# A change to a kernel

A Trainium2 kernel in Tile for eight cores. Each change is traced through the code before it is run; then its result is given, and at the end why.

## The inputs

From the reference program:

~~~python
D_MODEL = 1024
BATCH = 1
SEQ = 1024
DEPTH = 1
MIX_WIDTH = D_MODEL
HEAD_DIM = 64
A_WIDTH = MIX_WIDTH // 2
B_WIDTH = MIX_WIDTH - A_WIDTH
A_GROUPS = A_WIDTH // HEAD_DIM
A_GROUP_DIM = A_WIDTH // A_GROUPS
B_HEADS = B_WIDTH // HEAD_DIM
CHUNK = 128
Q_BLOCK = 128
D_FF = ((8 * D_MODEL // 3 + 255) // 256) * 256
COL_A_U = 0
COL_A_V = COL_A_U + A_WIDTH
COL_B_Q = COL_A_V + A_WIDTH
COL_B_K = COL_B_Q + B_WIDTH
COL_B_V = COL_B_K + B_WIDTH
COL_B_F = COL_B_V + B_WIDTH
IN_COLS = COL_B_F + B_HEADS
RMS_EPS = 1e-6
LN_EPS = 1e-5
kernel_name = "hymba_gmlp_fox_hybrid_block"
_first_inputs = setup_float32
_narrow_inputs = setup_float32
~~~

The reference program's inputs, by name, type and shape, before any split over the cores:

~~~text
x: bfloat16 [1, 1024, 1024]
pre_mix_gain: bfloat16 [1, 1024]
w_in: bfloat16 [1, 1024, 2568]
ln_v_gain: bfloat16 [1, 512]
ln_v_bias: bfloat16 [1, 512]
w_spatial: bfloat16 [1, 8, 128, 128]
b_spatial: bfloat16 [1, 8, 128]
b_forget: bfloat16 [1, 8]
out_norm_a_gain: bfloat16 [1, 512]
out_norm_b_gain: bfloat16 [1, 512]
w_out: bfloat16 [1, 1024, 1024]
post_mix_gain: bfloat16 [1, 1024]
pre_ffn_gain: bfloat16 [1, 1024]
w_ffn_in: bfloat16 [1, 1024, 5632]
w_ffn_out: bfloat16 [1, 2816, 1024]
post_ffn_gain: bfloat16 [1, 1024]
~~~

## The kernel

This version passes the check below. Lines that stand in the diff are not repeated here, as marked.

~~~python
from concourse import mybir
# ... lines 2 to 7 stand in the diff
S = 1024
# ... lines 9 to 28 stand in the diff
         tc.sbuf_pool(name="wts", bufs=1) as wp, \
# ... lines 30 to 172 stand in the diff
        act.activation(ta[:], t[:], ACT.Abs)
        te = ap.tile([128, NB], F32, name="te")
        act.activation(te[:], ta[:], ACT.Exp, scale=-1.0)
        tl = ap.tile([128, NB], F32, name="tl")
        act.activation(tl[:], te[:], ACT.Ln, bias=1.0)
        lf = ap.tile([128, NB], F32, name="lf")
# ... lines 179 to 346 stand in the diff
~~~

## The check

Each version is built for the chip and then run in the instruction-level simulator with its race detector on. The run must end, and the outputs must be finite and agree with the reference within bounds. A version can fail by a data race, a semaphore race, a deadlock, NaN or inf, wrong values, a read of memory that it has not written, or a refusal by the build. The simulator fills memory that was never written with NaN and refuses most reads of bytes that still belong to an earlier tile. Tile gives a tile its slot at its first write; tiles of one tag take their slots in the order in which the code first writes them, while other ready work may be reordered; a deadlock over slots is found when the kernel is built.

## Change 1, to the kernel above

~~~diff
--- before.py
+++ after.py
@@ -2,6 +2,7 @@
 import concourse.bass as bass
 BF = mybir.dt.bfloat16
 F32 = mybir.dt.float32
+I32 = mybir.dt.int32
 ACT = mybir.ActivationFunctionType
 ALU = mybir.AluOpType
 AX = mybir.AxisListType
@@ -9,20 +10,29 @@
 D = 1024
 KT = 8
 DFF = 2816
+DSH = DFF // 8
 NB = 8
 GROUP = [list(range(8))]
 NEG = -1.0e30
+ALL8 = ("core_a", "core_b", "hbm")
+DT = [(0, 128), (128, 128), (256, 96)]
 def input_shard_spec():
-    return {}
+    return {
+        "x": (None, ALL8, None),
+        "w_spatial": (None, ALL8, None, None),
+        "b_spatial": (None, ALL8, None),
+        "ln_v_gain": (None, ALL8),
+        "ln_v_bias": (None, ALL8),
+        "b_forget": (None, ALL8),
+        "w_ffn_out": (None, ALL8, None),
+    }
 def kernel(tc, ins, outs):
     nc = tc.nc
     out = outs[0]
     sp = nc.sync
     pe, dve, act, pool = nc.tensor, nc.vector, nc.scalar, nc.gpsimd
-    pid = sp.partition_id()
     x_d = ins["x"][0]
     w_in = ins["w_in"][0]
-    w_out_d = ins["w_out"][0]
     w_fi = ins["w_ffn_in"][0]
     w_fo = ins["w_ffn_out"][0]
     with tc.sbuf_pool(name="const", bufs=1) as cp, \
@@ -30,143 +40,181 @@
          tc.sbuf_pool(name="act", bufs=1) as ap, \
          tc.sbuf_pool(name="work", bufs=2) as wk, \
          tc.psum_pool(name="ptp", bufs=2) as ptp, \
-         tc.psum_pool(name="pmm", bufs=4) as pmm, \
-         tc.psum_pool(name="pbig", bufs=1) as pbig:
-        wqk = wp.tile([128, KT, 2, 64], BF, name="wqk")
-        wrow = wp.tile([128, KT, 193], BF, name="wrow")
-        vecs = cp.tile([32, 128], BF, name="vecs")
-        sp.dma_start(out=vecs[0:8, :], in_=ins["pre_mix_gain"][0].rearrange("(k p) -> k p", p=128))
-        sp.dma_start(out=vecs[8:12, :], in_=ins["out_norm_a_gain"][0].rearrange("(k p) -> k p", p=128))
-        sp.dma_start(out=vecs[12:16, :], in_=ins["out_norm_b_gain"][0].rearrange("(k p) -> k p", p=128))
-        sp.dma_start(out=vecs[16:24, :], in_=ins["pre_ffn_gain"][0].rearrange("(k p) -> k p", p=128))
-        sp.dma_start(out=vecs[24:32, :], in_=ins["b_spatial"][0])
-        w5 = w_in[:, 0:2560].rearrange("(k p) (j h c) -> p k j h c", p=128, j=5, c=64)
+         tc.psum_pool(name="pmm", bufs=6) as pmm:
+        def mmt(name):
+            return pmm.tile([128, 512], F32, tag="mm", name=name)
+        def bcast(dst, src, stream=None, **kw):
+            with tc.collective(replica_groups=GROUP, shared_outs=[dst], sems=1, stream=stream) as cc:
+                inc = cc.remote_dma_broadcast_einops(dst, src, remote_sem=cc.sems[0], **kw)
+                cc.wait_inc(cc.sems[0], inc, acquire=[dst])
+        x_own = ap.tile([128, D], BF, name="x_own")
+        sp.dma_start(out=x_own[:], in_=x_d)
+        vecs = cp.tile([24, 128], BF, name="vecs")
+        act.dma_start(out=vecs[0:8, :], in_=ins["pre_mix_gain"][0].rearrange("(k p) -> k p", p=128))
+        act.dma_start(out=vecs[8:12, :], in_=ins["out_norm_a_gain"][0].rearrange("(k p) -> k p", p=128))
+        act.dma_start(out=vecs[12:16, :], in_=ins["out_norm_b_gain"][0].rearrange("(k p) -> k p", p=128))
+        act.dma_start(out=vecs[16:24, :], in_=ins["pre_ffn_gain"][0].rearrange("(k p) -> k p", p=128))
+        pid = sp.partition_id()
+        wall = wp.tile([128, KT, 321], BF, name="wall")
         def wslice(j):
             return w_in[:, bass.ds(pid * 64 + 512 * j, 64)].rearrange("(k p) c -> p k c", p=128)
         with nc.allow_non_contiguous_dma(reason="head slices"):
-            sp.dma_start(out=wqk[:, :, 0, :], in_=wslice(2))
-            sp.dma_start(out=wqk[:, :, 1, :], in_=wslice(3))
-            sp.dma_start(out=wrow[:, :, 0:64], in_=wslice(4))
-            sp.dma_start(out=wrow[:, :, 64:128], in_=wslice(0))
-            sp.dma_start(out=wrow[:, :, 128:192], in_=wslice(1))
-            sp.dma_start(out=wrow[:, :, 192:193], in_=w_in[:, bass.ds(pid + 2560, 1)].rearrange("(k p) c -> p k c", p=128))
+            for o, j in ((0, 2), (64, 3), (128, 0), (192, 1), (256, 4)):
+                sp.dma_start(out=wall[:, :, o:o + 64], in_=wslice(j))
+            sp.dma_start(out=wall[:, :, 320:321], in_=w_in[:, bass.ds(pid + 2560, 1)].rearrange("(k p) c -> p k c", p=128))
             bf_b = cp.tile([128, 1], BF, name="bf_b")
-            sp.dma_start(out=bf_b[:], in_=ins["b_forget"][:, bass.ds(pid, 1)].to_broadcast([128, 1]))
-        xs = []
-        for b in range(NB):
-            xt = ap.tile([128, D], BF, name=f"x{b}")
-            sp.dma_start(out=xt[:], in_=x_d[b * 128:(b + 1) * 128, :])
-            xs.append(xt)
-        xown = ap.tile([128, D], BF, name="xown")
-        sp.dma_start(out=xown[:], in_=x_d[bass.ds(pid * 128, 128), :])
-        wsp = wp.tile([128, 8, 128], BF, name="wsp")
-        sp.dma_start(out=wsp[:], in_=ins["w_spatial"][0].rearrange("g t s -> t g s"))
-        lng = cp.tile([128, 512], BF, name="lng")
-        sp.dma_start(out=lng[:], in_=ins["ln_v_gain"][:, :].to_broadcast([128, 512]))
-        lnb = cp.tile([128, 512], BF, name="lnb")
-        sp.dma_start(out=lnb[:], in_=ins["ln_v_bias"][:, :].to_broadcast([128, 512]))
+            sp.dma_start(out=bf_b[:], in_=ins["b_forget"][:, :].to_broadcast([128, 1]))
+            bsp = cp.tile([128, 1], BF, name="bsp")
+            sp.dma_start(out=bsp[:], in_=ins["b_spatial"][0].rearrange("o t -> t o"))
+        wsp = wp.tile([128, 128], BF, name="wsp")
+        sp.dma_start(out=wsp[:], in_=ins["w_spatial"][0, 0])
+        lng = cp.tile([128, 64], BF, name="lng")
+        sp.dma_start(out=lng[:], in_=ins["ln_v_gain"][:, :].to_broadcast([128, 64]))
+        lnb = cp.tile([128, 64], BF, name="lnb")
+        sp.dma_start(out=lnb[:], in_=ins["ln_v_bias"][:, :].to_broadcast([128, 64]))
         wo = wp.tile([128, KT, D], BF, name="wo")
-        sp.dma_start(out=wo[:], in_=w_out_d.rearrange("(k p) n -> p k n", p=128))
-        gpm = cp.tile([128, D], BF, name="gpm")
-        sp.dma_start(out=gpm[:], in_=ins["post_mix_gain"][:, :].to_broadcast([128, D]))
-        gpf = cp.tile([128, D], BF, name="gpf")
-        sp.dma_start(out=gpf[:], in_=ins["post_ffn_gain"][:, :].to_broadcast([128, D]))
-        CH = [(c * 512, min(512, DFF - c * 512)) for c in range(6)]
-        wfi_src = w_fi.rearrange("(k p) (u f) -> p k u f", p=128, u=2)
-        wfis = []
-        for c0, cn in CH:
-            w_ = wk.tile([128, KT, 2, 512], BF, tag="wfi", name="wfi", bufs=2)
+        sp.dma_start(out=wo[:], in_=ins["w_out"][0].rearrange("(k p) n -> p k n", p=128))
+        xr = ap.tile([64, 2, D], BF, name="xr")
+        sp.dma_start(out=xr[:], in_=x_d.rearrange("(h p) d -> p h d", h=2))
+        gpm = cp.tile([64, D], BF, name="gpm")
+        sp.dma_start(out=gpm[:], in_=ins["post_mix_gain"][:, :].to_broadcast([64, D]))
+        gpf = cp.tile([64, D], BF, name="gpf")
+        sp.dma_start(out=gpf[:], in_=ins["post_ffn_gain"][:, :].to_broadcast([64, D]))
+        wfi = wp.tile([128, KT, 2, DSH], BF, name="wfi")
+        with nc.allow_non_contiguous_dma(reason="dff slices"):
             for u in range(2):
-                sp.dma_start(out=w_[:, :, u, 0:cn], in_=wfi_src[:, :, u, c0:c0 + cn])
-            wfis.append(w_)
-        wfos = []
-        wfo_src = w_fo.rearrange("(k p) n -> p k n", p=128)
-        for k0 in range(0, 22, 4):
-            k1 = min(22, k0 + 4)
-            w_ = wk.tile([128, 4, D], BF, tag="wfo", name="wfo", bufs=2)
-            sp.dma_start(out=w_[:, 0:k1 - k0, :], in_=wfo_src[:, k0:k1, :])
-            wfos.append(w_)
+                sp.dma_start(out=wfi[:, :, u, :], in_=w_fi[:, bass.ds(pid * DSH + DFF * u, DSH)].rearrange("(k p) c -> p k c", p=128))
+        wfo = wp.tile([128, 3, D], BF, name="wfo")
+        sp.dma_start(out=wfo[:, 0:2, :], in_=w_fo[0:256, :].rearrange("(k p) n -> p k n", p=128))
+        sp.dma_start(out=wfo[0:96, 2, :], in_=w_fo[256:352, :])
         ident = cp.tile([128, 128], BF, name="ident")
         dve.memset(ident[:], 0.0)
         pool.affine_select(out=ident[:], in_=ident[:], compare_op=ALU.not_equal, fill=1.0, base=0,
                            pattern=[[-1, 128]], channel_multiplier=1)
-        identf = cp.tile([128, 128], F32, name="identf")
-        dve.tensor_copy(identf[:], ident[:])
-        mask = cp.tile([128, 128], BF, name="mask")
-        dve.memset(mask[:], 0.0)
-        pool.affine_select(out=mask[:], in_=mask[:], compare_op=ALU.is_ge, fill=NEG, base=0,
-                           pattern=[[-1, 128]], channel_multiplier=1)
+        pv = ptp.tile([128, 24], BF, tag="tp", name="pv")
+        pe.transpose(pv[:], vecs[:], ident[0:24, 0:24])
+        vT = cp.tile([128, 24], F32, name="vT")
+        dve.tensor_copy(vT[:], pv[:])
+        def rsqrt(dst, src, n, eps, shape):
+            a = wk.tile(shape, F32, tag="rs_a", name="rs_a")
+            dve.tensor_scalar(a[:], src, 1.0 / n, eps, op0=ALU.mult, op1=ALU.add)
+            yi = wk.tile(shape, I32, tag="rs_y", name="rs_y")
+            dve.tensor_scalar(yi[:], a[:].bitcast(I32), 1, None, op0=ALU.logical_shift_right)
+            dve.tensor_scalar(yi[:], yi[:], -1.0, float(0x5F3759DF), op0=ALU.mult, op1=ALU.add)
+            y = yi[:].bitcast(F32)
+            t = wk.tile(shape, F32, tag="rs_t", name="rs_t")
+            for it in range(3):
+                if shape[1] == 1:
+                    dve.scalar_tensor_tensor(t[:], y, a[:], y, op0=ALU.mult, op1=ALU.mult)
+                else:
+                    dve.tensor_tensor(t[:], y, y, op=ALU.mult)
+                    dve.tensor_tensor(t[:], t[:], a[:], op=ALU.mult)
+                dve.tensor_scalar(t[:], t[:], -0.5, 1.5, op0=ALU.mult, op1=ALU.add)
+                dve.tensor_tensor(dst if it == 2 else y, y, t[:], op=ALU.mult)
+        junk = wk.tile([128, 512], F32, tag="junk", name="junk", bufs=1)
+        junkv = wk.tile([128, 512], F32, tag="junkv", name="junkv", bufs=1)
+        s2 = wk.tile([128, 2], F32, tag="s2", name="s2")
+        act.activation(junk[:], x_own[:, 0:512], ACT.Square, accum_out=s2[:, 0:1])
+        dve.tensor_tensor_reduce(junkv[:], x_own[:, 512:1024], x_own[:, 512:1024], 1.0, 0.0, ALU.mult, ALU.add, s2[:, 1:2])
+        ss = wk.tile([128, 1], F32, tag="ss", name="ss")
+        dve.tensor_tensor(ss[:], s2[:, 0:1], s2[:, 1:2], op=ALU.add)
+        r = wk.tile([128, 1], F32, tag="r", name="r")
+        rsqrt(r[:], ss[:], D, 1e-6, [128, 1])
+        xn = ap.tile([128, D], BF, name="xn")
+        xTo = ap.tile([128, KT, 128], BF, name="xTo")
+        xTe = [ap.tile([128, 8, 4, 128], BF, name=f"xTe{h}") for h in range(2)]
+        for kh in range(2):
+            sl = slice(kh * 512, kh * 512 + 512)
+            dve.tensor_scalar(xn[:, sl], x_own[:, sl], r[:], None, op0=ALU.mult)
+            pt = ptp.tile([128, 4, 128], BF, tag="tp", name="pt")
+            for k in range(4):
+                pe.transpose(pt[:, k, :], xn[:, (kh * 4 + k) * 128:(kh * 4 + k + 1) * 128], ident[:])
+            if kh == 0:
+                dve.tensor_tensor(xTo[:, 0:4, :], pt[:], vT[:, 0:4].unsqueeze(2).to_broadcast([128, 4, 128]), op=ALU.mult)
+            else:
+                for k in range(4):
+                    act.activation(xTo[:, 4 + k, :], pt[:, k, :], ACT.Copy, scale=vT[:, 4 + k:5 + k])
+            bcast(xTe[kh][:], xTo[:, kh * 4:kh * 4 + 4, :], repeat="R p k f -> S p R k f")
+        qT = ap.tile([97, 2, 8, 64], BF, name="qT")
+        kT = ap.tile([97, S], BF, name="kT")
+        pool.memset(qT[64:97], 1.0)
+        pool.memset(kT[64:97, :], 0.0)
+        pool.memset(kT[96:97, :], 1.0)
+        va = ap.tile([128, NB, 65], BF, name="va")
+        pool.memset(va[:, :, 64:65], 1.0)
         maskT = cp.tile([128, 128], BF, name="maskT")
-        dve.memset(maskT[:], 0.0)
+        pool.memset(maskT[:], 0.0)
         pool.affine_select(out=maskT[:], in_=maskT[:], compare_op=ALU.is_ge, fill=NEG, base=0,
                            pattern=[[1, 128]], channel_multiplier=-1)
+        maskS = []
+        for h in range(2):
+            ms = cp.tile([128, 256], BF, name=f"ms{h}")
+            m2 = wk.tile([128, 256], BF, tag="m2", name="m2")
+            pool.memset(ms[:], 0.0)
+            pool.memset(m2[:], 0.0)
+            pool.affine_select(out=ms[:], in_=ms[:], compare_op=ALU.is_ge, fill=NEG, base=h * 64,
+                               pattern=[[-1, 256]], channel_multiplier=1)
+            pool.affine_select(out=m2[:], in_=m2[:], compare_op=ALU.is_ge, fill=NEG, base=h * 64 + 64,
+                               pattern=[[-1, 256]], channel_multiplier=1)
+            pool.tensor_copy(ms[64:128, :], m2[64:128, :])
+            maskS.append(ms)
         triu = cp.tile([128, 128], F32, name="triu")
-        dve.memset(triu[:], 1.0)
+        pool.memset(triu[:], 1.0)
         pool.affine_select(out=triu[:], in_=triu[:], compare_op=ALU.is_ge, fill=0.0, base=0,
                            pattern=[[1, 128]], channel_multiplier=-1)
         onesf = cp.tile([128, 128], F32, name="onesf")
-        dve.memset(onesf[:], 1.0)
-        mhalf = cp.tile([128, 1], F32, name="mhalf")
-        dve.memset(mhalf[:], -0.5)
-        def rsqrt(dst, ss, n, eps):
-            t = wk.tile([128, 1], F32, tag="rs_t", name="rs_t")
-            dve.tensor_scalar(t[:], ss, 1.0 / n, eps, op0=ALU.mult, op1=ALU.add)
-            pool.tensor_tensor(dst, t[:], mhalf[:], op=ALU.pow)
-        pv = ptp.tile([128, 32], BF, tag="tp", name="pv")
-        pe.transpose(pv[:], vecs[:], ident[0:32, 0:32])
-        vT = cp.tile([128, 32], F32, name="vT")
-        dve.tensor_copy(vT[:], pv[:])
-        for k in range(KT):
-            dve.tensor_scalar(wqk[:, k], wqk[:, k], vT[:, k:k + 1], None, op0=ALU.mult)
-            dve.tensor_scalar(wrow[:, k, :], wrow[:, k, :], vT[:, k:k + 1], None, op0=ALU.mult)
-        for g in range(8):
-            pool.affine_select(out=wsp[:, g, :], in_=wsp[:, g, :], compare_op=ALU.is_ge, fill=0.0, base=0,
-                               pattern=[[-1, 128]], channel_multiplier=1)
-        wspT = wp.tile([128, 8, 128], BF, name="wspT")
-        pws = ptp.tile([128, 8, 128], BF, tag="tp", name="pws")
-        for g in range(8):
-            pe.transpose(pws[:, g, :], wsp[:, g, :], ident[:])
-        act.copy(wspT[:], pws[:])
-        xT = ap.tile([128, KT, S], BF, name="xT", tag="xT")
-        qT = ap.tile([65, S], BF, name="qT")
-        kT = ap.tile([65, S], BF, name="kT")
-        dve.memset(kT[64:65, :], 1.0)
-        va = ap.tile([128, NB, 65], BF, name="va")
-        dve.memset(va[:, :, 64:65], 1.0)
-        uv = ap.tile([128, NB, 128], BF, name="uv")
-        fl = ap.tile([128, NB], F32, name="fl")
-        junk = wk.tile([128, D], F32, tag="junk", name="junk", bufs=1)
-        for b in range(NB):
-            ss = wk.tile([128, 1], F32, tag="ss", name="ss")
-            act.activation(junk[:], xs[b][:], ACT.Square, accum_out=ss[:])
-            r = wk.tile([128, 1], F32, tag="r", name="r")
-            rsqrt(r[:], ss[:], D, 1e-6)
-            xn = wk.tile([128, D], BF, tag="xn", name="xn")
-            dve.tensor_scalar(xn[:], xs[b][:], r[:], None, op0=ALU.mult)
-            pt = ptp.tile([128, KT, 128], BF, tag="tp", name="pt")
-            for k in range(KT):
-                pe.transpose(pt[:, k, :], xn[:, k * 128:(k + 1) * 128], ident[:])
-            dve.tensor_copy(xT[:, :, b * 128:(b + 1) * 128], pt[:])
-            pr = pmm.tile([128, 193], F32, tag="mm", name="pr")
-            for k in range(KT):
-                pe.matmul(pr[:], xT[:, k, b * 128:(b + 1) * 128], wrow[:, k, :], start=(k == 0), stop=(k == KT - 1))
-            act.activation(uv[:, b, :], pr[:, 64:192], ACT.Gelu)
-            dve.tensor_copy(va[:, b, 0:64], pr[:, 0:64])
-            dve.tensor_copy(fl[:, b:b + 1], pr[:, 192:193])
-            if b % 4 == 3:
-                h0 = (b // 4) * 512
-                pq = pmm.tile([128, 512], F32, tag="mm", name="pq")
-                for k in range(KT):
-                    pe.matmul(pq[:], wqk[:, k].rearrange("p a c -> p (a c)"), xT[:, k, h0:h0 + 512],
-                              start=(k == 0), stop=(k == KT - 1))
-                dve.tensor_copy(qT[0:64, h0:h0 + 512], pq[0:64, :])
-                act.copy(kT[0:64, h0:h0 + 512], pq[64:128, :])
-        uvr = ap.tile([128, 8, 128], BF, name="uvr")
-        with tc.collective(replica_groups=GROUP, shared_outs=[uvr[:]], sems=1) as cc:
-            inc = cc.remote_dma_broadcast_einops(uvr[:], uv[:], remote_sem=cc.sems[0], rearrange="R P S F -> S P R F")
-            cc.wait_inc(cc.sems[0], inc, acquire=[uvr[:]])
+        pool.memset(onesf[:], 1.0)
+        E16 = cp.tile([128, 16], F32, name="E16")
+        dve.tensor_reduce(E16[:], ident[:].rearrange("p (r j) -> p j r", j=16), axis=AX.X, op=ALU.add)
+        sel = cp.tile([128, 4, 64], BF, name="sel")
+        pool.memset(sel[:], 0.0)
+        for b in range(4):
+            pool.tensor_copy(sel[:, b, b * 16:(b + 1) * 16], E16[:])
         bff = cp.tile([128, 1], F32, name="bff")
         dve.tensor_copy(bff[:], bf_b[:])
+        bspf = cp.tile([128, 1], F32, name="bspf")
+        dve.tensor_copy(bspf[:], bsp[:])
+        pool.affine_select(out=wsp[:], in_=wsp[:], compare_op=ALU.is_ge, fill=0.0, base=0,
+                           pattern=[[-1, 128]], channel_multiplier=1)
+        pws = ptp.tile([128, 128], BF, tag="tp", name="pws")
+        pe.transpose(pws[:], wsp[:], ident[:])
+        wspT = wp.tile([128, 128], BF, name="wspT")
+        dve.tensor_copy(wspT[:], pws[:])
+        uvp = ap.tile([128, NB, 128], F32, name="uvp")
+        fl = ap.tile([128, NB], F32, name="fl")
+        pq = [mmt("pq0"), mmt("pq1")]
+        prs = {}
+        def qk_mm(n, kh):
+            for k in range(4):
+                pe.matmul(pq[n][:].rearrange("p (r q) -> p r q", q=128), wall[:, kh * 4 + k, 0:128],
+                          xTe[kh][:, n * 4:n * 4 + 4, k, :], start=(kh == 0 and k == 0), stop=(kh == 1 and k == 3))
+        def row_mm(b, kh):
+            if kh == 0:
+                prs[b] = mmt("pr")
+            for k in range(4):
+                pe.matmul(prs[b][:, 0:193], xTe[kh][:, b, k, :], wall[:, kh * 4 + k, 128:321],
+                          start=(kh == 0 and k == 0), stop=(kh == 1 and k == 3))
+        def row_evac(b):
+            p_ = prs[b]
+            dve.tensor_copy(fl[:, b:b + 1], p_[:, 192:193])
+            dve.tensor_copy(va[:, b, 0:64], p_[:, 128:192])
+            act.copy(uvp[:, b, :], p_[:, 0:128])
+        qk_mm(0, 0)
+        qk_mm(1, 0)
+        for b in range(4):
+            row_mm(b, 0)
+        for b in range(4):
+            row_mm(b, 1)
+            row_evac(b)
+        for b in range(4, 8):
+            row_mm(b, 0)
+            row_mm(b, 1)
+            row_evac(b)
+        for n in range(2):
+            qk_mm(n, 1)
+            dve.tensor_copy(qT[0:64, :, n * 4:n * 4 + 4, :].rearrange("p h r q -> p r h q"),
+                            pq[n][0:64, :].rearrange("p (r h q) -> p r h q", r=4, h=2))
+            act.copy(kT[0:64, n * 512:(n + 1) * 512], pq[n][64:128, :])
         t = ap.tile([128, NB], F32, name="t")
         dve.tensor_scalar(t[:], fl[:], bff[:], None, op0=ALU.add)
         ta = ap.tile([128, NB], F32, name="ta")
@@ -179,168 +227,232 @@
         dve.scalar_tensor_tensor(lf[:], t[:], 0.0, tl[:], op0=ALU.min, op1=ALU.subtract)
         pre = ap.tile([128, NB], F32, name="pre")
         zer = cp.tile([128, NB], F32, name="zer")
-        dve.memset(zer[:], 0.0)
-        dve.memset(pre[:, 0:1], 0.0)
+        pool.memset(zer[:], 0.0)
+        pool.memset(pre[:, 0:1], 0.0)
         dve.tensor_tensor_scan(pre[:, 1:NB], lf[:, 0:NB - 1], zer[:, 0:NB - 1], 0.0, op0=ALU.add, op1=ALU.add)
-        pc = pmm.tile([128, NB], F32, tag="mm", name="pc")
-        pe.matmul(pc[:], triu[:], lf[:], start=True, stop=False)
-        pe.matmul(pc[:], onesf[:], pre[:], start=False, stop=True)
-        nc1 = ap.tile([128, NB], F32, name="nc1")
-        dve.tensor_scalar(nc1[:], pc[:], -1.0, None, op0=ALU.mult)
-        nc8 = ap.tile([128, NB], F32, name="nc8")
-        dve.tensor_scalar(nc8[:], pc[:], -8.0, None, op0=ALU.mult)
-        dg = ap.tile([128, NB, 128], F32, name="dg", tag="t4a")
-        for b in range(NB):
-            pool.tensor_scalar(dg[:, b, :], identf[:], nc8[:, b:b + 1], 0.0, op0=ALU.mult, op1=ALU.add)
-        cb = ap.tile([128, S], F32, name="cb", tag="t4b")
-        for h in range(2):
-            pcb = pmm.tile([128, 512], F32, tag="mm", name="pcb")
-            pe.matmul(pcb[:], onesf[:], dg[:, 4 * h:4 * h + 4, :].rearrange("p a b -> p (a b)"), start=True, stop=True)
-            act.copy(cb[:, h * 512:(h + 1) * 512], pcb[:])
-        m8 = ap.tile([128, NB], F32, name="m8")
-        mneg = ap.tile([128, NB], BF, name="mneg")
-        bo = ap.tile([128, NB, 64], BF, name="bo")
-        PT = [ap.tile([128, S - 128 * k], BF, name=f"PT{k}") for k in range(NB)]
-        for h in range(2):
-            for i in range(4 * h, 4 * h + 4):
-                n = (i + 1) * 128
-                ps = pbig.tile([128, S], F32, tag="big", name="ps")
-                for c in range(0, n, 512):
+        pc = mmt("pc")
+        pe.matmul(pc[:, 0:NB], triu[:], lf[:], start=True, stop=False)
+        pe.matmul(pc[:, 0:NB], onesf[:], pre[:], start=False, stop=True)
+        n8 = ap.tile([128, NB], F32, name="n8")
+        dve.tensor_scalar(n8[:], pc[:, 0:NB], -8.0, None, op0=ALU.mult)
+        c3 = ap.tile([128, NB, 3], BF, name="c3")
+        rr = ap.tile([128, NB], F32, name="rr")
+        dve.tensor_copy(c3[:, :, 0], n8[:])
+        dve.tensor_tensor(rr[:], n8[:], c3[:, :, 0], op=ALU.subtract)
+        dve.tensor_copy(c3[:, :, 1], rr[:])
+        dve.tensor_tensor(rr[:], rr[:], c3[:, :, 1], op=ALU.subtract)
+        dve.tensor_copy(c3[:, :, 2], rr[:])
+        for n in range(2):
+            pcr = mmt("pcr")
+            for b in range(4):
+                pe.matmul(pcr[64:67, b * 128:(b + 1) * 128], c3[:, n * 4 + b, :], ident[:], start=True, stop=True)
+            if n == 0:
+                dve.tensor_copy(kT[64:67, 0:512], pcr[64:67, :])
+            else:
+                act.copy(kT[64:67, 512:1024], pcr[64:67, :])
+        vg = ap.tile([128, NB, 64], F32, name="vg")
+        act.activation(vg[:], uvp[:, :, 64:128], ACT.Gelu)
+        ug = ap.tile([128, NB, 64], BF, name="ug")
+        act.activation(ug[:], uvp[:, :, 0:64], ACT.Gelu)
+        PACK = [[0], [1, 7], [2, 6], [3, 5], [4]]
+        OFF = {}
+        o_ = 0
+        for grp in PACK:
+            for kb in grp:
+                OFF[kb] = o_
+                o_ += (8 - kb) * 64
+        PT = [ap.tile([128, 2304], BF, name=f"PT{h}") for h in range(2)]
+        m8p = ap.tile([128, 2, 4, 2], F32, name="m8p")
+        mneg = ap.tile([128, 2, 4], BF, name="mneg")
+        bo = [ap.tile([64, 8, 64], BF, name=f"bo{h}") for h in range(2)]
+        br = [ap.tile([64, 8, 64], BF, name=f"br{h}") for h in range(2)]
+        def scores_max(h):
+            w = 192 + 64 * h
+            for i in range(4):
+                n = 256 * i + w
+                for ci, c in enumerate(range(0, n, 512)):
                     cn = min(512, n - c)
                     last = c + cn == n
-                    pe.matmul(ps[:, c:c + cn], qT[0:64, i * 128:(i + 1) * 128], kT[0:64, c:c + cn], start=True, stop=not last)
-                pe.matmul(ps[:, n - 128:n], ident[:], mask[:], start=False, stop=True)
-                jk = wk.tile([128, S], F32, tag="junk2", name="jk", bufs=1)
-                dve.tensor_tensor_reduce(jk[:, 0:n], ps[:, 0:n], cb[:, 0:n], 1.0, -3.0e38, ALU.add, ALU.max, m8[:, i:i + 1])
-            dve.tensor_scalar(mneg[:, 4 * h:4 * h + 4], m8[:, 4 * h:4 * h + 4], -1.0, None, op0=ALU.mult)
-            pm = pmm.tile([128, 512], F32, tag="mm", name="pm")
+                    ps = mmt("ps")
+                    pe.matmul(ps[:, 0:cn], qT[0:67, h, 2 * i:2 * i + 2, :].rearrange("p r q -> p (r q)"), kT[0:67, c:c + cn],
+                              start=True, stop=not last)
+                    if last:
+                        pe.matmul(ps[:, 256 * i - c:cn], ident[:], maskS[h][:, 0:w], start=False, stop=True)
+                    dve.tensor_reduce(m8p[:, h, i, ci:ci + 1], ps[:, 0:cn], axis=AX.X, op=ALU.max)
+            dve.tensor_scalar(mneg[:, h, 0:2], m8p[:, h, 0:2, 0], -1.0, None, op0=ALU.mult)
+            m_ = wk.tile([128, 2], F32, tag="m_", name="m_")
+            dve.tensor_tensor(m_[:], m8p[:, h, 2:4, 0], m8p[:, h, 2:4, 1], op=ALU.max)
+            dve.tensor_scalar(mneg[:, h, 2:4], m_[:], -1.0, None, op0=ALU.mult)
+            pm = mmt("pm")
             for i in range(4):
-                pe.matmul(pm[64:65, i * 128:(i + 1) * 128], mneg[:, 4 * h + i:4 * h + i + 1], ident[:], start=True, stop=True)
-            dve.tensor_copy(qT[64:65, h * 512:(h + 1) * 512], pm[64:65, :])
-            for kb in range(4 * h + 4):
-                q0 = max(kb * 128, h * 512)
-                q1 = (h + 1) * 512
-                pst = pmm.tile([128, 512], F32, tag="mm", name="pst")
-                diag = kb >= 4 * h
-                pe.matmul(pst[:, 0:q1 - q0], kT[:, kb * 128:(kb + 1) * 128], qT[:, q0:q1], start=True, stop=not diag)
-                if diag:
-                    pe.matmul(pst[:, 0:128], ident[:], maskT[:], start=False, stop=True)
-                act.activation(PT[kb][:, q0 - kb * 128:q1 - kb * 128], pst[:, 0:q1 - q0], ACT.Exp, bias=nc1[:, kb:kb + 1], scale=0.125)
-            po = pmm.tile([128, 4, 65], F32, tag="mm", name="po")
-            for i in range(4 * h, 4 * h + 4):
-                for kb in range(i + 1):
-                    pe.matmul(po[:, i - 4 * h, :], PT[kb][:, (i - kb) * 128:(i - kb + 1) * 128], va[:, kb, :],
-                              start=(kb == 0), stop=(kb == i))
-            rd = wk.tile([128, 4, 1], F32, tag="rd", name="rd")
-            dve.reciprocal(rd[:], po[:, :, 64:65])
-            dve.tensor_tensor(bo[:, 4 * h:4 * h + 4, :], po[:, :, 0:64], rd[:].to_broadcast([128, 4, 64]), op=ALU.mult)
-        br = ap.tile([128, 8, 64], BF, name="br")
-        with tc.collective(replica_groups=GROUP, shared_outs=[br[:]], sems=1) as cc:
-            inc = cc.remote_dma_broadcast_einops(br[:], bo[:], remote_sem=cc.sems[0], rearrange="R P S F -> S P R F")
-            cc.wait_inc(cc.sems[0], inc, acquire=[br[:]])
-        vown = uvr[:, :, 64:128]
-        uown = uvr[:, :, 0:64]
-        vc = ap.tile([128, 8, 64], F32, name="vc")
-        dve.tensor_copy(vc[:], vown)
-        st = wk.tile([128, 6], F32, tag="st", name="st")
-        dve.bn_stats(st[:], vc[:].rearrange("p a b -> p (a b)"))
-        mv = wk.tile([128, 2], F32, tag="mv", name="mv")
-        dve.bn_aggr(mv[:], st[:])
-        rv = wk.tile([128, 1], F32, tag="rv", name="rv")
-        rsqrt(rv[:], mv[:, 1:2], 1.0, 1e-5)
-        vln = ap.tile([128, 512], F32, name="vln")
-        dve.tensor_scalar(vln[:], vc[:].rearrange("p a b -> p (a b)"), mv[:, 0:1], rv[:], op0=ALU.subtract, op1=ALU.mult)
-        pool.tensor_tensor(vln[:], vln[:], lng[:], op=ALU.mult)
-        vlb = ap.tile([128, 8, 64], BF, name="vlb")
-        pool.tensor_tensor(vlb[:].rearrange("p a b -> p (a b)"), vln[:], lnb[:], op=ALU.add)
-        pa = pmm.tile([128, 8, 64], F32, tag="mm", name="pa")
-        for g in range(8):
-            pe.matmul(pa[:, g, :], wspT[:, g, :], vlb[:, g, :], start=True, stop=True)
-        ta2 = ap.tile([128, 8, 64], F32, name="ta2")
-        dve.tensor_tensor(ta2[:], pa[:], vT[:, 24:32].unsqueeze(2).to_broadcast([128, 8, 64]), op=ALU.add)
-        aout = ap.tile([128, 512], BF, name="aout")
-        dve.tensor_tensor(aout[:].rearrange("p (a b) -> p a b", a=8), ta2[:], uown, op=ALU.mult)
-        def half_mix(src, goff, koff, tag):
-            ss_ = wk.tile([128, 1], F32, tag="ss" + tag, name="ss" + tag)
-            act.activation(junk[:, 0:512], src, ACT.Square, accum_out=ss_[:])
-            r_ = ap.tile([128, 1], F32, name="r" + tag)
-            rsqrt(r_[:], ss_[:], 512, 1e-6)
-            pt_ = ptp.tile([128, 4, 128], BF, tag="tp", name="pt" + tag)
+                pe.matmul(pm[96:97, i * 128:(i + 1) * 128], mneg[:, h, i:i + 1], ident[:], start=True, stop=True)
+            dve.tensor_copy(qT[96:97, h].rearrange("p r q -> p (r q)"), pm[96:97, :])
+        def probs(h):
+            for grp in PACK:
+                pst = mmt("pst")
+                o = 0
+                for kb in grp:
+                    n = (8 - kb) * 64
+                    pe.matmul(pst[:, o:o + n], kT[:, kb * 128:(kb + 1) * 128], qT[:, h, kb:8, :].rearrange("p r q -> p (r q)"),
+                              start=True, stop=False)
+                    pe.matmul(pst[:, o:o + 64], ident[:], maskT[:, h * 64:h * 64 + 64], start=False, stop=True)
+                    o += n
+                act.activation(PT[h][:, OFF[grp[0]]:OFF[grp[0]] + o], pst[:, 0:o], ACT.Exp, scale=0.125)
+        def pv_out(h):
+            for g in range(2):
+                po = mmt("po")
+                pov = po[0:64, 0:260].rearrange("p (r c) -> p r c", c=65)
+                for R in range(4 * g, 4 * g + 4):
+                    for kb in range(R + 1):
+                        c = OFF[kb] + (R - kb) * 64
+                        pe.matmul(pov[:, R - 4 * g, :], PT[h][:, c:c + 64], va[:, kb, :], start=(kb == 0), stop=(kb == R))
+                rd = wk.tile([64, 4, 1], F32, tag="rd", name="rd")
+                dve.reciprocal(rd[:], pov[:, :, 64:65])
+                dve.tensor_tensor(bo[h][:, 4 * g:4 * g + 4, :], pov[:, :, 0:64], rd[:].to_broadcast([64, 4, 64]), op=ALU.mult)
+            bcast(br[h][:], bo[h][:], rearrange="R P S F -> S P R F")
+        scores_max(0)
+        st = ap.tile([128, NB, 6], F32, name="st")
+        for b in range(NB):
+            dve.bn_stats(st[:, b, :], vg[:, b, :])
+        stE = ap.tile([128, 8, NB, 6], F32, name="stE")
+        bcast(stE[:], st[:], repeat="R p b s -> S p R b s")
+        probs(0)
+        scores_max(1)
+        pv_out(0)
+        probs(1)
+        pv_out(1)
+        mv = ap.tile([128, NB, 2], F32, name="mv")
+        for b in range(NB):
+            stc = wk.tile([128, 8, 6], F32, tag="stc", name="stc")
+            dve.tensor_copy(stc[:], stE[:, :, b, :])
+            dve.bn_aggr(mv[:, b, :], stc[:].rearrange("p r s -> p (r s)"))
+        rv = ap.tile([128, NB], F32, name="rv")
+        rsqrt(rv[:], mv[:, :, 1], 1.0, 1e-5, [128, NB])
+        dve.tensor_tensor(vg[:], vg[:], mv[:, :, 0:1].to_broadcast([128, NB, 64]), op=ALU.subtract)
+        dve.tensor_tensor(vg[:], vg[:], rv[:].unsqueeze(2).to_broadcast([128, NB, 64]), op=ALU.mult)
+        dve.tensor_tensor(vg[:], vg[:], lng[:].unsqueeze(1).to_broadcast([128, NB, 64]), op=ALU.mult)
+        vl = ap.tile([128, NB, 64], BF, name="vl")
+        dve.tensor_tensor(vl[:], vg[:], lnb[:].unsqueeze(1).to_broadcast([128, NB, 64]), op=ALU.add)
+        pa = mmt("pa")
+        pe.matmul(pa[:], wspT[:], vl[:].rearrange("p b c -> p (b c)"), start=True, stop=True)
+        ao = ap.tile([128, NB, 64], BF, name="ao")
+        dve.scalar_tensor_tensor(ao[:], pa[:].rearrange("p (b c) -> p b c", c=64), bspf[:], ug[:], op0=ALU.add, op1=ALU.mult)
+        ar = ap.tile([128, 8, 64], BF, name="ar")
+        bcast(ar[:], ao[:], rearrange="R P S F -> S P R F")
+        sa = wk.tile([128, 1], F32, tag="sa", name="sa")
+        arf = ar[:].rearrange("p r c -> p (r c)")
+        dve.tensor_tensor_reduce(junkv[:], arf, arf, 1.0, 0.0, ALU.mult, ALU.add, sa[:])
+        ra = ap.tile([128, 1], F32, name="ra")
+        rsqrt(ra[:], sa[:], 512, 1e-6, [128, 1])
+        pta = ptp.tile([128, 4, 128], BF, tag="tp", name="pta")
+        for k in range(4):
+            pe.transpose(pta[:, k, :], arf[:, k * 128:(k + 1) * 128], ident[:])
+        aT = ap.tile([128, 4, 128], BF, name="aT")
+        dve.tensor_tensor(aT[:], pta[:], vT[:, 8:12].unsqueeze(2).to_broadcast([128, 4, 128]), op=ALU.mult)
+        mixa = ap.tile([64, 2, D], F32, name="mixa")
+        for n in range(2):
+            pma = mmt("pma")
             for k in range(4):
-                pe.transpose(pt_[:, k, :], src[:, k * 128:(k + 1) * 128], ident[:])
-            sT = ap.tile([128, 4, 128], BF, name="sT" + tag)
-            dve.tensor_tensor(sT[:], pt_[:], vT[:, goff:goff + 4].unsqueeze(2).to_broadcast([128, 4, 128]), op=ALU.mult)
-            pms = []
+                pe.matmul(pma[:], aT[:, k, :], wo[:, k, n * 512:(n + 1) * 512], start=(k == 0), stop=(k == 3))
+            for h in range(2):
+                act.activation(mixa[:, h, n * 512:(n + 1) * 512], pma[h * 64:(h + 1) * 64, :], ACT.Copy,
+                               scale=ra[h * 64:(h + 1) * 64, :])
+        h1 = [ap.tile([64, D], F32, name=f"h1{h}") for h in range(2)]
+        n2e = [ap.tile([128, 8, KT, 64], BF, name=f"n2e{h}") for h in range(2)]
+        def mix_chain(h):
+            brf = br[h][:].rearrange("p r c -> p (r c)")
+            sb = wk.tile([64, 1], F32, tag="sb", name="sb")
+            act.activation(junk[0:64, :], brf, ACT.Square, accum_out=sb[:])
+            ptb = ptp.tile([128, 4, 64], BF, tag="tp", name="ptb")
+            for k in range(4):
+                pe.transpose(ptb[:, k, :], brf[:, k * 128:(k + 1) * 128], ident[0:64, 0:64])
+            bT = wk.tile([128, 4, 64], BF, tag="bT", name="bT")
+            dve.tensor_tensor(bT[:], ptb[:], vT[:, 12:16].unsqueeze(2).to_broadcast([128, 4, 64]), op=ALU.mult)
+            rb = wk.tile([64, 1], F32, tag="rb", name="rb")
+            rsqrt(rb[:], sb[:], 512, 1e-6, [64, 1])
+            mix = wk.tile([64, D], F32, tag="mix", name="mix")
+            sm2 = wk.tile([64, 2], F32, tag="sm2", name="sm2")
             for n in range(2):
-                p_ = pmm.tile([128, 512], F32, tag="mm", name="pmix")
+                sl = slice(n * 512, (n + 1) * 512)
+                pmb = mmt("pmb")
                 for k in range(4):
-                    pe.matmul(p_[:], sT[:, k, :], wo[:, koff + k, n * 512:(n + 1) * 512], start=(k == 0), stop=(k == 3))
-                pms.append(p_)
-            return r_, pms
-        ra, pma = half_mix(aout[:], 8, 0, "A")
-        mixa = ap.tile([128, D], F32, name="mixa", tag="t4a")
-        for n in range(2):
-            act.activation(mixa[:, n * 512:(n + 1) * 512], pma[n][:], ACT.Copy, scale=ra[:])
-        rb, pmb = half_mix(br[:].rearrange("p a b -> p (a b)"), 12, 4, "B")
-        mix = ap.tile([128, D], F32, name="mix", tag="t4b")
-        s2 = wk.tile([128, 2], F32, tag="s2", name="s2")
-        for n in range(2):
-            sl = slice(n * 512, (n + 1) * 512)
-            dve.scalar_tensor_tensor(mix[:, sl], pmb[n][:], rb[:], mixa[:, sl], op0=ALU.mult, op1=ALU.add)
-            act.activation(junk[:, sl], mix[:, sl], ACT.Square, accum_out=s2[:, n:n + 1])
-        ssm = wk.tile([128, 1], F32, tag="ssm", name="ssm")
-        dve.tensor_tensor(ssm[:], s2[:, 0:1], s2[:, 1:2], op=ALU.add)
-        rm = ap.tile([128, 1], F32, name="rm")
-        rsqrt(rm[:], ssm[:], D, 1e-6)
-        h1 = ap.tile([128, D], F32, name="h1")
-        s3 = wk.tile([128, 2], F32, tag="s3", name="s3")
-        for n in range(2):
-            sl = slice(n * 512, (n + 1) * 512)
-            dve.scalar_tensor_tensor(mix[:, sl], mix[:, sl], rm[:], gpm[:, sl], op0=ALU.mult, op1=ALU.mult)
-            dve.tensor_tensor(h1[:, sl], mix[:, sl], xown[:, sl], op=ALU.add)
-            act.activation(junk[:, sl], h1[:, sl], ACT.Square, accum_out=s3[:, n:n + 1])
-        ssh = wk.tile([128, 1], F32, tag="ssh", name="ssh")
-        dve.tensor_tensor(ssh[:], s3[:, 0:1], s3[:, 1:2], op=ALU.add)
-        rh = ap.tile([128, 1], F32, name="rh")
-        rsqrt(rh[:], ssh[:], D, 1e-6)
-        n2 = ap.tile([128, D], BF, name="n2")
-        dve.tensor_scalar(n2[:], h1[:], rh[:], None, op0=ALU.mult)
-        pn = ptp.tile([128, KT, 128], BF, tag="tp", name="pn")
-        for k in range(KT):
-            pe.transpose(pn[:, k, :], n2[:, k * 128:(k + 1) * 128], ident[:])
-        n2T = ap.tile([128, KT, 128], BF, name="n2T")
-        dve.tensor_tensor(n2T[:], pn[:], vT[:, 16:24].unsqueeze(2).to_broadcast([128, KT, 128]), op=ALU.mult)
-        ffT = ap.tile([128, 22, 128], BF, name="ffT")
-        for ci, (c0, cn) in enumerate(CH):
-            pg = pmm.tile([128, 512], F32, tag="mm", name="pg")
-            pu = pmm.tile([128, 512], F32, tag="mm", name="pu")
+                    pe.matmul(pmb[0:64, :], bT[:, k, :], wo[:, 4 + k, sl], start=(k == 0), stop=(k == 3))
+                dve.scalar_tensor_tensor(mix[:, sl], pmb[0:64, :], rb[:], mixa[:, h, sl], op0=ALU.mult, op1=ALU.add)
+                act.activation(junk[0:64, :], mix[:, sl], ACT.Square, accum_out=sm2[:, n:n + 1])
+            sm = wk.tile([64, 1], F32, tag="sm", name="sm")
+            dve.tensor_tensor(sm[:], sm2[:, 0:1], sm2[:, 1:2], op=ALU.add)
+            rm = wk.tile([64, 1], F32, tag="rm", name="rm")
+            rsqrt(rm[:], sm[:], D, 1e-6, [64, 1])
+            sh2 = wk.tile([64, 2], F32, tag="sh2", name="sh2")
+            for n in range(2):
+                sl = slice(n * 512, (n + 1) * 512)
+                dve.scalar_tensor_tensor(mix[:, sl], mix[:, sl], rm[:], gpm[:, sl], op0=ALU.mult, op1=ALU.mult)
+                dve.tensor_tensor(h1[h][:, sl], mix[:, sl], xr[:, h, sl], op=ALU.add)
+                act.activation(junk[0:64, :], h1[h][:, sl], ACT.Square, accum_out=sh2[:, n:n + 1])
+            sh = wk.tile([64, 1], F32, tag="sh", name="sh")
+            dve.tensor_tensor(sh[:], sh2[:, 0:1], sh2[:, 1:2], op=ALU.add)
+            rh = wk.tile([64, 1], F32, tag="rh", name="rh")
+            rsqrt(rh[:], sh[:], D, 1e-6, [64, 1])
+            n2 = wk.tile([64, D], BF, tag="n2", name="n2")
+            n2T = wk.tile([128, KT, 64], BF, tag="n2T", name="n2T")
+            pn = ptp.tile([128, KT, 64], BF, tag="tp", name="pn")
+            dve.tensor_scalar(n2[:], h1[h][:], rh[:], None, op0=ALU.mult)
             for k in range(KT):
-                pe.matmul(pg[:, 0:cn], n2T[:, k, :], wfis[ci][:, k, 0, 0:cn], start=(k == 0), stop=(k == KT - 1))
-            for k in range(KT):
-                pe.matmul(pu[:, 0:cn], n2T[:, k, :], wfis[ci][:, k, 1, 0:cn], start=(k == 0), stop=(k == KT - 1))
-            sg = wk.tile([128, 512], BF, tag="sg", name="sg")
-            act.activation(sg[:, 0:cn], pg[:, 0:cn], ACT.Silu)
-            ff = wk.tile([128, 512], BF, tag="ff", name="ff")
-            dve.tensor_tensor(ff[:, 0:cn], sg[:, 0:cn], pu[:, 0:cn], op=ALU.mult)
-            pf = ptp.tile([128, 4, 128], BF, tag="tp", name="pf")
-            nk = cn // 128
-            for k in range(nk):
-                pe.transpose(pf[:, k, :], ff[:, k * 128:(k + 1) * 128], ident[:])
-            act.copy(ffT[:, ci * 4:ci * 4 + nk, :], pf[:, 0:nk, :])
-        py = pbig.tile([128, D], F32, tag="big", name="py")
-        for k in range(22):
+                pe.transpose(pn[:, k, :], n2[:, k * 128:(k + 1) * 128], ident[0:64, 0:64])
+            dve.tensor_tensor(n2T[:], pn[:], vT[:, 16:24].unsqueeze(2).to_broadcast([128, KT, 64]), op=ALU.mult)
+            bcast(n2e[h][:], n2T[:], repeat="R p k f -> S p R k f")
+        ffT = [ap.tile([128, 3, 8, 64], BF, name=f"ffT{h}") for h in range(2)]
+        ys = [ap.tile([128, 4, D], BF, name=f"ys{h}") for h in range(2)]
+        yr = [ap.tile([128, 4, D], BF, name=f"yr{h}") for h in range(2)]
+        def ffn_in(h):
+            for d, (d0, dn) in enumerate(DT):
+                pg, pu = mmt("pg"), mmt("pu")
+                for u, p_ in ((0, pg), (1, pu)):
+                    for k in range(KT):
+                        pe.matmul(p_[0:dn, :].rearrange("p (r q) -> p r q", q=64), wfi[:, k, u, d0:d0 + dn], n2e[h][:, :, k, :],
+                                  start=(k == 0), stop=(k == KT - 1))
+                sg = wk.tile([128, 512], BF, tag="sg", name="sg")
+                act.activation(sg[0:dn, :], pg[0:dn, :], ACT.Silu)
+                dve.tensor_tensor(ffT[h][0:dn, d].rearrange("p r q -> p (r q)"), sg[0:dn, :], pu[0:dn, :], op=ALU.mult)
+        def ffn_out(h, pieces):
+            for b0, b1 in pieces:
+                for b in range(b0, b1):
+                    for n in range(2):
+                        py = mmt("py")
+                        for d, (d0, dn) in enumerate(DT):
+                            pe.matmul(py[:], ffT[h][0:dn, d, :, b * 16:(b + 1) * 16], wfo[0:dn, d, n * 512:(n + 1) * 512],
+                                      start=(d == 0), stop=(d == 2))
+                        if n == 0:
+                            act.copy(ys[h][:, b, 0:512], py[:])
+                        else:
+                            dve.tensor_copy(ys[h][:, b, 512:1024], py[:])
+                bcast(yr[h][:, b0:b1, :], ys[h][:, b0:b1, :], rearrange="R (S j) b F -> S (R j) b F")
+        every = [ap.tile([64, 8, D], BF, name=f"every{h}") for h in range(2)]
+        outv = out[0].rearrange("(r h p) d -> h p r d", h=2, p=64)
+        def final(h):
+            pY = [mmt("pY0"), mmt("pY1")]
+            sy2 = wk.tile([64, 2], F32, tag="sy2", name="sy2")
             for n in range(2):
-                pe.matmul(py[:, n * 512:(n + 1) * 512], ffT[:, k, :], wfos[k // 4][:, k % 4, n * 512:(n + 1) * 512],
-                          start=(k == 0), stop=(k == 21))
-        s4 = wk.tile([128, 1], F32, tag="s4", name="s4")
-        act.activation(junk[:], py[:], ACT.Square, accum_out=s4[:])
-        ry = ap.tile([128, 1], F32, name="ry")
-        rsqrt(ry[:], s4[:], D, 1e-6)
-        dve.scalar_tensor_tensor(mix[:], py[:], ry[:], gpf[:], op0=ALU.mult, op1=ALU.mult)
-        ho = ap.tile([128, D], BF, name="ho")
-        dve.tensor_tensor(ho[:], mix[:], h1[:], op=ALU.add)
-        every = ap.tile([128, 8, D], BF, name="every", tag="xT")
-        with tc.collective(replica_groups=GROUP, shared_outs=[every[:]], sems=1) as cc:
-            inc = cc.remote_dma_broadcast_einops(every[:], ho[:], remote_sem=cc.sems[0], repeat="R p f -> S p R f")
-            cc.wait_inc(cc.sems[0], inc, acquire=[every[:]])
-        sp.dma_start(out=out[0].rearrange("(n p) d -> p n d", p=128), in_=every[:])
+                for b in range(4):
+                    pe.matmul(pY[n][0:64, :], sel[:, b, :], yr[h][:, b, n * 512:(n + 1) * 512], start=(b == 0), stop=(b == 3))
+                act.activation(junk[0:64, :], pY[n][0:64, :], ACT.Square, accum_out=sy2[:, n:n + 1])
+            sy = wk.tile([64, 1], F32, tag="sy", name="sy")
+            dve.tensor_tensor(sy[:], sy2[:, 0:1], sy2[:, 1:2], op=ALU.add)
+            ry = wk.tile([64, 1], F32, tag="ry", name="ry")
+            rsqrt(ry[:], sy[:], D, 1e-6, [64, 1])
+            ho = wk.tile([64, D], BF, tag="ho", name="ho")
+            yy = wk.tile([64, D], F32, tag="yy", name="yy")
+            for n in range(2):
+                sl = slice(n * 512, (n + 1) * 512)
+                dve.scalar_tensor_tensor(yy[:, sl], pY[n][0:64, :], ry[:], gpf[:, sl], op0=ALU.mult, op1=ALU.mult)
+                dve.tensor_tensor(ho[:, sl], yy[:, sl], h1[h][:, sl], op=ALU.add)
+            bcast(every[h][:], ho[:], repeat="R p f -> S p R f")
+            sp.dma_start(out=outv[h], in_=every[h][:])
+        mix_chain(0)
+        mix_chain(1)
+        ffn_in(0)
+        ffn_out(0, [(0, 2), (2, 4)])
+        ffn_in(1)
+        final(0)
+        ffn_out(1, [(0, 2), (2, 3), (3, 4)])
+        final(1)
~~~

### Trace

1. The diff, hunk by hunk.
 - Header: `I32`, `DSH` = 352, `ALL8`, `DT`; seven inputs become sharded.
 - Pools: `pbig` goes, `pmm` rises from 4 to 6 buffers, all under tag `"mm"` through `mmt`; `bcast` wraps a collective.
 - Loads: `x_own`, `wall` [128,8,321], `wfi` [128,8,2,352], `wfo` [128,3,1024] resident; the rotating `wfi`/`wfo` tags go.
 - `rsqrt` becomes an integer guess with three Newton steps on the vector engine.
 - x is normalised per core and broadcast in `xTe[0..1]`; projections use `pq`, `prs`.
 - Forget gate: `c3` splits -8c in three bf16 rows at `kT[64:67]`.
 - Attention: `maskS`, `PT[h]`, `m8p`, `bo[h]`, `br[h]`.
 - Group A: stats broadcast in `stE`, then `ao`, `ar`, `mixa`.
 - FFN: `n2e[h]`, `ffT[h]`, `ys[h]`, `yr[h]`, `every[h]`, with a reduction through `sel`.

2. PSUM: is there room? `ptp` has 2 buffers and its largest tile is 1 KiB, so 2 banks. `pmm` has 6 tiles of [128,512] F32, one bank each. The sum is 8 banks, exactly the memory.

3. Do the `"mm"` slots deadlock? `pq0` and `pq1` take two slots, `prs[0..3]` the other four. `row_mm(0,1)` and `row_evac(0)` need no new slot, and their end frees one for block 4. Blocks 4 to 7 each open and evacuate in turn. `qk_mm(n,1)` closes the two long groups last. No cycle appears. In `final`, `pY0` and `pY1` need two slots while every earlier tile has its own evacuation before it.

4. Do interleaved groups clear each other's bits? `pq` and `prs` groups lie in different banks. In `probs`, group [1,7] runs kb=1 at columns 0:448 with its mask, then kb=7 at 448:512 with start; the first is complete by then, and the Trainium skill's PSUM page says a start clears bits, not data. `pov`, `pcr` and `pm` likewise finish each column group before the next.

5. Are the masks right? Row p of a pair tile is token (2i+r)*128+h*64+q with p=r*64+q. `ms` allows column j up to h*64+p for p<64, and `m2` allows up to h*64+64+p, copied to `ms[64:128, :]`. For h=0, i=2: n=704, chunks 512 and 192, mask columns 0:192, which equals w. For h=1, i=3: n=1024, last chunk columns 256:512, w=256. `m8p` has `ci` 0 alone for i<2 and both for i≥2, just as the two reductions read it. This closes.

6. Is every row of the 97-row contraction written? `pool.memset(qT[64:97], 1.0)` and `pool.memset(kT[64:97, :], 0.0)` cover 64 to 96; row 96 of `kT` is 1. Rows 67 to 95 contribute zero, row 96 the negated maximum. `PT` packs 512+512+512+512+256 = 2304 columns, its declared width.

7. FFN exchange: the columns of `ffT[h][0:dn, d, :, b*16:(b+1)*16]` are (r, j), so partition r*16+j of `ys` goes to core r, as `R (S j) b F -> S (R j) b F` says. `E16[p, j]` is 1 at p mod 16 = j, and `sel[:, b, ...]` places it at row b*16+j. The sum over R is right. `wfo[0:96, 2, :]` matches `DT`'s last 96 rows, so unwritten rows are not read.

8. `rsqrt`: the shift is on int32, then -1·x + 0x5F3759DF in fp32 costs some tens of integer units, which Newton absorbs. At `it == 2` the result goes to `dst`. Values are sound.

9. SBUF: a large rewrite keeps many new tiles resident; do they fit? Bytes per partition, with `wts`, `const`, `act` and `work` all open in one `with`. `wts`: wall 5136, wsp 256, wo 16384, wfi 11264, wfo 6144, wspT 256; sum 39440. `const`: gpm and gpf 4096, `ms0` and `ms1` 1024, triu and onesf 1024, sel 512, the rest about 1344; sum about 8000.

10. `act` has `bufs=1`, and each tile there has its own name, hence its own tag and slot.
 - x_own 2048, xr 4096, xn 2048, xTo 2048: 10240.
 - xTe: 8·4·128·2 = 8192, twice: 16384, running 26624.
 - qT 2048, kT 2048, va 1040, uvp 4096: 35856.
 - vg 2048, ug 1024, PT 2·4608, bo and br 4·1024: 52240.
 - stE 1536, st 192, vl, ao, ar, aT 4096: 58064.
 - mixa 8192, h1 2·4096: 74448.
 - n2e 2·8192, ffT 2·3072: 96976.
 - ys 2·8192, yr 2·8192: 129744.
 - every: 8·1024·2 = 16384, twice: 162512.

11. `work`, two buffers except the junk tiles: junk and junkv 4096, mix 8192, yy 8192, n2 4096, ho 4096, n2T 2048, sg 2048, m2 1024, bT 1024, stc 384; sum 35200 before small tiles.

12. Total: 39440 + 8000 + 162512 + 35200 = 245152 bytes, about 239 KiB. The Trainium skill's SBUF page gives 224 KiB active per partition on trn2 and about 208 KiB usable, 212992 bytes. The excess is about 31 KiB over the usable space and 15 KiB over all of it.

13. Could anything shrink the sum? Tiles of 64 partitions (`every`, `h1`, `mixa`, `mix`, `yy`) still reserve their bytes on all 128 partitions. The old code shared slots: `every` had `tag="xT"`, `mixa` had `tag="t4a"`, `mix` had `tag="t4b"`. The new code drops those tags, and a dead `xTe` keeps its slot since no later tile names its tag. The same sum for the old text, with `wfi` 32768 and `wfo` 16384 in `work`, is near 185 KB, which fits; so the method agrees with a kernel that builds.

14. Remaining place: the order of `ALL8` against `partition_id` decides which shard a core holds. The printed lines do not show the mapping; it stays open and ranks below.

15. Weighing: the space shortage holds on every schedule and is met while the pools are laid out, before any instruction runs. The arithmetic, masks, banks and exchanges look right. The forecast is a refusal by the build for lack of SBUF space; the residual doubt is whether the allocator could pack the 64-partition tiles or dead tiles more tightly.

Verdict before the run: the build refuses it (chance of passing: 11 in 100).

### Result

The version was refused by the build.

~~~text
AssertionError: matmul: the stationary operand (lhsT) lowers to [[1536, 128], [64, 8], [1, 16]], which must be a [K, M] pattern with exactly one free dimension (got 3 dims including the partition dim); slice or rearrange lhsT so its free dims merge (the compiler back end: "RHS AP can only have one free dimension")
~~~

## Trying a fix

The message refuses a stationary operand of 128 partitions and two free dimensions, [64, 8] and [1, 16]. It is `ffT[h][0:dn, d, :, b * 16:(b + 1) * 16]` in `ffn_out`: one partition row is 3·8·64 = 1536 elements, r steps by 64 and j by 1 over 16, so they cannot merge. The change's `ffT` layout (r, q) set it off. The other printed stationary slices are contiguous. A repair needs the same (r, j) column order in one free dimension for each b, so that the exchange and `sel` still match; storing (b, r, j) at the Silu product supplies it. Steps 9 to 13 also count 245152 bytes against 212992, a fault this refusal would precede, so dead tiles get shared tags: `xTe`/`every`, `PT`/`ffT`, `mixa`/`ys[0]`, `n2e[0]`/`ys[1]`.

~~~diff
--- before.py
+++ after.py
@@ -123,5 +123,5 @@
         xn = ap.tile([128, D], BF, name="xn")
         xTo = ap.tile([128, KT, 128], BF, name="xTo")
-        xTe = [ap.tile([128, 8, 4, 128], BF, name=f"xTe{h}") for h in range(2)]
+        xTe = [ap.tile([128, 8, 4, 128], BF, name=f"xTe{h}", tag=f"xev{h}") for h in range(2)]
         for kh in range(2):
             sl = slice(kh * 512, kh * 512 + 512)
@@ -262,5 +262,5 @@
                 OFF[kb] = o_
                 o_ += (8 - kb) * 64
-        PT = [ap.tile([128, 2304], BF, name=f"PT{h}") for h in range(2)]
+        PT = [ap.tile([128, 2304], BF, name=f"PT{h}", tag=f"PT{h}") for h in range(2)]
         m8p = ap.tile([128, 2, 4, 2], F32, name="m8p")
         mneg = ap.tile([128, 2, 4], BF, name="mneg")
@@ -350,5 +350,5 @@
         aT = ap.tile([128, 4, 128], BF, name="aT")
         dve.tensor_tensor(aT[:], pta[:], vT[:, 8:12].unsqueeze(2).to_broadcast([128, 4, 128]), op=ALU.mult)
-        mixa = ap.tile([64, 2, D], F32, name="mixa")
+        mixa = ap.tile([64, 2, D], F32, name="mixa", tag="mixys")
         for n in range(2):
             pma = mmt("pma")
@@ -359,5 +359,5 @@
                                scale=ra[h * 64:(h + 1) * 64, :])
         h1 = [ap.tile([64, D], F32, name=f"h1{h}") for h in range(2)]
-        n2e = [ap.tile([128, 8, KT, 64], BF, name=f"n2e{h}") for h in range(2)]
+        n2e = [ap.tile([128, 8, KT, 64], BF, name=f"n2e{h}", tag=f"n2e{h}") for h in range(2)]
         def mix_chain(h):
             brf = br[h][:].rearrange("p r c -> p (r c)")
@@ -402,6 +402,6 @@
             dve.tensor_tensor(n2T[:], pn[:], vT[:, 16:24].unsqueeze(2).to_broadcast([128, KT, 64]), op=ALU.mult)
             bcast(n2e[h][:], n2T[:], repeat="R p k f -> S p R k f")
-        ffT = [ap.tile([128, 3, 8, 64], BF, name=f"ffT{h}") for h in range(2)]
-        ys = [ap.tile([128, 4, D], BF, name=f"ys{h}") for h in range(2)]
+        ffT = [ap.tile([128, 3, 4, 128], BF, name=f"ffT{h}", tag=f"PT{h}") for h in range(2)]
+        ys = [ap.tile([128, 4, D], BF, name=f"ys{h}", tag=("mixys", "n2e0")[h]) for h in range(2)]
         yr = [ap.tile([128, 4, D], BF, name=f"yr{h}") for h in range(2)]
         def ffn_in(h):
@@ -414,5 +414,7 @@
                 sg = wk.tile([128, 512], BF, tag="sg", name="sg")
                 act.activation(sg[0:dn, :], pg[0:dn, :], ACT.Silu)
-                dve.tensor_tensor(ffT[h][0:dn, d].rearrange("p r q -> p (r q)"), sg[0:dn, :], pu[0:dn, :], op=ALU.mult)
+                dve.tensor_tensor(ffT[h][0:dn, d].rearrange("p b (r j) -> p r b j", r=8),
+                                  sg[0:dn, :].rearrange("p (r b j) -> p r b j", r=8, b=4),
+                                  pu[0:dn, :].rearrange("p (r b j) -> p r b j", r=8, b=4), op=ALU.mult)
         def ffn_out(h, pieces):
             for b0, b1 in pieces:
@@ -421,5 +423,5 @@
                         py = mmt("py")
                         for d, (d0, dn) in enumerate(DT):
-                            pe.matmul(py[:], ffT[h][0:dn, d, :, b * 16:(b + 1) * 16], wfo[0:dn, d, n * 512:(n + 1) * 512],
+                            pe.matmul(py[:], ffT[h][0:dn, d, b, :], wfo[0:dn, d, n * 512:(n + 1) * 512],
                                       start=(d == 0), stop=(d == 2))
                         if n == 0:
@@ -428,5 +430,5 @@
                             dve.tensor_copy(ys[h][:, b, 512:1024], py[:])
                 bcast(yr[h][:, b0:b1, :], ys[h][:, b0:b1, :], rearrange="R (S j) b F -> S (R j) b F")
-        every = [ap.tile([64, 8, D], BF, name=f"every{h}") for h in range(2)]
+        every = [ap.tile([64, 8, D], BF, name=f"every{h}", tag=f"xev{h}") for h in range(2)]
         outv = out[0].rearrange("(r h p) d -> h p r d", h=2, p=64)
         def final(h):
~~~

The stationary operand becomes 128 adjacent columns in the old (r, j) order, and the product writes three free dimensions. Sharing saves 16384 + 6144 + 8192 + 8192 = 38912 bytes and leaves 206240 plus small tiles, under about 208 KiB by a narrow margin. Each later tile of a tag is first written after the earlier one's last read in code order, so no slot cycle is expected. Doubts remain over the strided exchanges, `ALL8` shard order and races no earlier run has reached. Chance of passing: 50 in 100.

The patched version passed the check.

The run confirms that the matmul accepts the new slice and that the outputs agree; the patched version was not run on a chip. The patch cures the fault. The shared tags were never run apart from it, so "a fault this refusal would precede" is unproven: no space error was shown. They give up the overlap of `ys[0]`'s first write with the reads of `mixa` in `mix_chain(1)`.

## Why change 1 failed

The deciding rule comes from the message: lhsT may have one free dimension (in a matmul without `perf_mode=DoubleRow`), so its later dimensions must merge. Two merge only if the outer step equals the inner count times the inner step, here 16. Before the change, `ffT[:, k, :]` was one run of 128 elements, which protected these lines. The build refuses the failing version, so no program of it exists and nothing reaches a chip.

The trace in hindsight. The outcome was reached by a wrong cause: a lack of SBUF space, from steps 9 to 13. Step 7 quoted the failing slice but tested only which columns go to which core, never whether it is legal as lhsT. Step 15 forecasts the wrong refusal: it says that the shortage "is met while the pools are laid out, before any instruction runs", but what stopped the build was the matmul's assertion, and no space error came before it. The sums recount: 39440 + 8000 + 162512 + 35200 = 245152, 32160 above 212992; small tiles are left out. Whether the space check would have refused as well is not run, because the patched version mends the slice and shares the slots together. Step 14 rested on an unprinted mapping; the passing run settles it, since the patch leaves `ALL8` as it was.

To carry over. When a change slices a multi-dimensional tile as the stationary operand of a matmul without `perf_mode=DoubleRow`, write out the steps and counts of its free dimensions and check that they merge into one, because the build refuses two.
